# A change to a kernel

A Trainium2 kernel in raw Bass. Each change is traced through the code before it is run; then its result is given, and at the end why.

## The inputs

From the reference program:

~~~python
D_MODEL = 2048
BATCH = 1
SEQ = 512
DEPTH = 1
D_PLE = 256
RMS_EPS = 1e-6
POOL_WINDOWS = (2, 4, 8, 16)
N_POOL_GROUPS = 4
POOL_GROUP_DIM = 128
D_POOL = N_POOL_GROUPS * POOL_GROUP_DIM
N_HEADS = 12
QK_NOPE_DIM = 128
QK_ROPE_DIM = 64
QK_HEAD_DIM = QK_NOPE_DIM + QK_ROPE_DIM
V_HEAD_DIM = 128
Q_LORA_RANK = 512
KV_LORA_RANK = 512
D_ATTN = N_HEADS * V_HEAD_DIM
ROPE_THETA = 10000.0
Q_BLOCK = 128
D_MIX = D_POOL + D_ATTN
D_IN = D_POOL + Q_LORA_RANK + KV_LORA_RANK + QK_ROPE_DIM
PEER_HEADS = 8
PEER_N_KEYS = 128
PEER_N_EXPERTS = PEER_N_KEYS * PEER_N_KEYS
PEER_TOPK = 16
PEER_HALF_DIM = 128
PEER_QUERY_DIM = 2 * PEER_HALF_DIM
PEER_TOKEN_CHUNK = 128
PEER_V_SCALE = 0.5
kernel_name = "hymba_pool_mla_peer_block"
_drawn_inputs = setup_inputs
def setup_inputs(seed: int = 0) -> dict:
    key = jax.random.key(seed)
    ks = jax.random.split(key, 24)
    f32 = jnp.float32
    nrm = lambda k, shape, sc: jax.random.normal(k, shape, f32) * sc
    gain = lambda k, shape: 1.0 + 0.02 * jax.random.normal(k, shape, f32)
    L = DEPTH
    return {
        "x": jax.random.normal(ks[0], (BATCH, SEQ, D_MODEL), f32),
        "p": jax.random.normal(ks[1], (DEPTH, BATCH, SEQ, D_PLE), f32),
        "positions": jnp.broadcast_to(jnp.arange(SEQ, dtype=jnp.int32), (BATCH, SEQ)),
        "mix_norm_g": gain(ks[2], (L, D_MODEL)),
        "w_in": nrm(ks[3], (L, D_MODEL, D_IN), D_MODEL ** -0.5),
        "pool_w": nrm(ks[4], (L, N_POOL_GROUPS, POOL_GROUP_DIM, POOL_GROUP_DIM), POOL_GROUP_DIM ** -0.5),
        "pool_scale": gain(ks[5], (L, D_POOL)),
        "q_norm_g": gain(ks[6], (L, Q_LORA_RANK)),
        "w_uq": nrm(ks[7], (L, Q_LORA_RANK, N_HEADS * QK_HEAD_DIM), Q_LORA_RANK ** -0.5),
        "kv_norm_g": gain(ks[8], (L, KV_LORA_RANK)),
        "w_ukv": nrm(ks[9], (L, KV_LORA_RANK, N_HEADS * (QK_NOPE_DIM + V_HEAD_DIM)), KV_LORA_RANK ** -0.5),
        "w_o": nrm(ks[10], (L, D_MIX, D_MODEL), D_MIX ** -0.5),
        "ffn_norm_g": gain(ks[11], (L, D_MODEL)),
        "peer_wq": nrm(ks[12], (L, D_MODEL, PEER_HEADS * PEER_QUERY_DIM), D_MODEL ** -0.5),
        "peer_sub_keys": nrm(ks[13], (L, PEER_HEADS, 2, PEER_N_KEYS, PEER_HALF_DIM), PEER_HALF_DIM ** -0.5),
        "peer_u": nrm(ks[14], (L, PEER_N_EXPERTS, D_MODEL), D_MODEL ** -0.5),
        "peer_v": nrm(ks[15], (L, PEER_N_EXPERTS, D_MODEL), PEER_V_SCALE),
        "ple_norm_g": gain(ks[16], (L, D_MODEL)),
        "ple_w_gate": nrm(ks[17], (L, D_MODEL, D_MODEL), D_MODEL ** -0.5),
        "ple_w_proj": nrm(ks[18], (L, D_PLE, D_MODEL), D_PLE ** -0.5),
        "final_norm_g": gain(ks[19], (D_MODEL,)),
    }
def setup_inputs(seed=0):
    import zlib
    import numpy as np
    out = dict(_drawn_inputs(seed))
    spreads = {}
    factors = {'pool_scale': 18.488,
     'q_norm_g': 5.738,
     'kv_norm_g': 4.477,
     'ple_norm_g': 64.0,
     'final_norm_g': 8.472,
     'ffn_norm_g': 5.907}
    for name, (base, spread) in spreads.items():
        noise = np.random.default_rng([zlib.crc32(name.encode()), seed]).standard_normal(out[name].shape)
        drawn = base * np.exp(spread * noise) if base else spread * noise
        out[name] = __import__('jax').numpy.asarray(drawn.astype(out[name].dtype))
    for name, factor in factors.items():
        out[name] = (out[name] * factor).astype(out[name].dtype)
    return out
~~~

## The kernel

This version passes the check below. Parts that the changes do not touch are left out, as marked.

~~~python
from contextlib import ExitStack
import concourse.bass as bass
import numpy as np
from concourse import mybir
F32 = mybir.dt.float32
F32R = mybir.dt.float32r
BF16 = mybir.dt.bfloat16
U32 = mybir.dt.uint32
I32 = mybir.dt.int32
ALU = mybir.AluOpType
ACT = mybir.ActivationFunctionType
AX = mybir.AxisListType
P = 128
T = 512
D = 2048
DC = D // P
TC = T // P
# ... lines 18 to 23 left out
PH = 8
TOPK = 16
# ... lines 26 to 28 left out
HK = PH * TOPK
# ... lines 30 to 32 left out
TK = 42
# ... lines 34 to 46 left out
U_ALONE = U_WQ + 2 * PH + 2 * (PH - 1)
# ... lines 48 to 52 left out
U_PEER = U_WQ + 2 * PH + N_GROUPS
PER_GROUP = 7
N_PEER = PER_GROUP * N_GROUPS
U_PROJ = U_PEER + N_PEER
U_AHEAD = U_PEER + 1 + PER_GROUP
N_AHEAD = U_PROJ - U_AHEAD
U_GATE = U_PROJ + 2
C_IDENT, C_IOTA, C_MASK, C_DUP = 0, 128, 256, 384
C_GAIN = 512
G_MIX, G_FFN, G_PLE, G_FIN, G_Q, G_KV, G_POOL = (C_GAIN + o for o in (0, 16, 32, 48, 64, 68, 72))
N_GAIN = 76
TB = 32
N_TB = TW // TB
PUT_TB = P // TB
ONE_TB = N_TB - PUT_TB
OH = 8
# ... lines 69 to 76 stand in the diff
G_DOT = 15
KEPT_GROUPS = N_GROUPS - 1
KEPT = {1: 6, 3: 7}
def build_block(nc, x_t, p_t, positions, gains, consts, rope_cols, pool_inv, w_in, pool_w, w_head, w_v,
                w_o, w_q, keys, u_t, u_rows, v_t, v, w_proj, w_gate, out_t):
    ctx = ExitStack()
    with ctx:
        base = (nc.sbuf_base + 63) // 64 * 64
        h_dram = nc.dram_tensor("spilled_scores", (N_GROUPS, P, TW), F32, kind="Internal").ap()
        g_dram = nc.dram_tensor("gate_matrix", (N_TB, P, NK, TB), F32, kind="Internal").ap()
        def at(name, offset, shape, dtype=F32):
            return nc.alloc_sbuf_tensor_at(name, shape, dtype, offset=base + offset)
        K = 1024
# ... lines 90 to 93 left out
        h_at, one, two, rest = 40 * K, 72 * K, 136 * K, 200 * K
# ... lines 95 to 119 left out
        expert = at("expert", rest + 15 * K, [P, PH, TOPK], U32)
# ... lines 121 to 127 left out
        fold = at("fold", rest + 2 * K + 736, [P, TK])
        expert_c = at("expert_c", rest + 17 * K + 576, [P, PH, TOPK], U32)
# ... lines 130 to 151 left out
        key_p = at("key_p", two + 55 * K, [P, T])
        key_r = at("key_r", two + 57 * K, [P, T])
        pool_wt = at("pool_wt", two + 59 * K, [P, 4, P])
        dup = at("dup", two + 61 * K, [P, P])
        k_all = at("k_all", one, [P, 2 * PH, NK])
        q_f = [at(f"q_f{i}", one + (8 + 2 * i) * K, [P, T]) for i in range(2)]
        s_f = [at(f"s_f{i}", one + (12 + 2 * i) * K, [P, TC, NK]) for i in range(2)]
        s_cut = at("s_cut", one + 16 * K, [P, TC, NK])
        carrier = at("carrier", one + 54 * K, [P, 1])
        cand = at("cand", one + 18 * K, [P, TC, PAIRS_ALL])
        cand_cut = at("cand_cut", one + 18 * K + 2304, [P, TC, PAIRS_ALL])
# ... lines 163 to 168 stand in the diff
        sel = [at(f"sel{i}", one + (42 + 2 * i) * K, [P, TC, PH, TOPK]) for i in range(3)]
        pair_e = at("pair_e", one + 59 * K, [P, 2, TOPK])
        cell = at("cell", rest + 18 * K + 832, [P, PH, TOPK], U32)
        put_gate = at("put_gate", rest + 19 * K + 320, [P, PH, TOPK])
        t_v = [at(f"t_v{i}", one + 48 * K + 256 * i, [P, TC, TOPK]) for i in range(2)]
        t_i = [at(f"t_i{i}", one + 49 * K + 256 * i, [P, TC, TOPK], U32) for i in range(2)]
        b_v = at("b_v", one + 50 * K, [P, TC, TOPK])
        b_pos = at("b_pos", one + 50 * K + 256, [P, TC, TOPK], U32)
        pos_hl = at("pos_hl", one + 51 * K, [P, 2, TC * TOPK], U32)
        b_exp = at("b_exp", one + 52 * K, [P, TC, TOPK])
# ... lines 179 to 181 left out
        hk_ij = at("hk_ij", one, [P, N_OH, 2 * OH, RUN], BF16)
        hk_g = at("hk_g", one + 3584, [P, N_OH, 3 * OH, RUN], BF16)
        hk_gate = at("hk_gate", one + 8960, [P, N_OH * OH])
# ... lines 185 to 293 left out
        e_scaled, e_gelu, e_gated, e_hi, e_ready = (
            sem(f"e_{n}") for n in ("scaled", "gelu", "gated", "hi", "ready"))
# ... lines 296 to 302 left out
        row_in = [sem(f"row_in{i}") for i in range(4)]
        top_row_in = sem("top_row_in")
        row_done = sem("row_done")
        dots_gelu, mix_ready = sem("dots_gelu"), sem("mix_ready")
        acc_turned, acc_added = sem("acc_turned"), sem("acc_added")
        p_in = sem("p_in")
        p_hi, p_ready = sem("p_hi"), sem("p_ready")
        x3_hi_ready, x3_ready, h3_sq = (sem(f"x3_{n}") for n in ("hi", "ready", "sq"))
        proj_done, act_proj_out, dve_proj_out = sem("proj_done"), sem("act_proj_out"), sem("dve_proj_out")
        gate_pre, gate_sig, gate_mul, h_end = (sem(f"gate_{n}") for n in ("pre", "sig", "mul", "end"))
        end_sq = sem("end_sq")
# ... lines 314 to 320 stand in the diff
            return m if m or not par else GROUP
        def head_block(j):
            return j if j < HEAD_HALF else j - HEAD_HALF + 8
        def chunk(tensor, n):
            if isinstance(n, int):
                return tensor[:, n, :]
            return tensor[:, bass.ds(n, 1), :].rearrange("p a t -> p (a t)")
        def row_slot(k):
            return (k - TOP) % 2 if k < FRONT else (k - FRONT) % 4
        def row_loads(k):
            if k < FRONT:
                return (k - TOP) // 2 + 1
            return (k - FRONT) // 4 + 1 + (EARLY // 2 if row_slot(k) < 2 else 0)
# ... lines 334 to 389 left out
        def quarters_before(q):
            return (q + 1) * 4 * GATE_UNITS // N_OH
        def begun(i):
            return min(q for q in range(N_OH) if quarters_before(q) > 4 * i)
        def ended(i):
            return min(q for q in range(N_OH) if quarters_before(q) >= 4 * i + 4)
        block = ctx.enter_context(nc.Block())
        @block.sync
        def _(sp):
# ... lines 399 to 428 left out
            with sp.Fori(1, N_IN) as n:
# ... lines 430 to 446 left out
            with sp.Fori(0, DC) as n:
# ... lines 448 to 452 left out
            with sp.Fori(1, PH) as i:
# ... lines 454 to 456 left out
            def load_alone(e):
                load_unit(U_ALONE + e, packed(u_t, spilled(2 * (PH - 1) + e) if U_ALONE + e < U_PEER else U_ALONE + e - U_PEER))
            for e in range(PLAIN + 2):
                load_alone(e)
            def store_block(b, s):
                sp.wait_ge(g_out, min((TB // OH) * 2 * (b + 1), 2 * N_OH))
# ... lines 463 to 474 left out
            sp.wait_ge(gates_put, 16 * TOPK * PH)
# ... lines 476 to 492 left out
            def peer_group(g, par, first=False, last=False):
# ... lines 494 to 496 left out
                if not first and not last:
# ... lines 498 to 500 left out
                for q in range(4):
                    load_peer(g, 3 + q - (1 if last else 0), par, v_t, g * 4 + q, first=first)
                    if last and q == 1:
# ... lines 504 to 511 left out
            with sp.Fori(1, N_GROUPS // 2 - 1) as g2:
# ... lines 513 to 515 left out
            peer_group(N_GROUPS - 1, 1, last=True)
            for n in range(2):
                load_unit(U_PROJ + n, packed(w_proj, n))
            with sp.Fori(0, DC) as n:
# ... lines 520 to 526 left out
        def _(pe):
            def passes(out, blk, slot, m_hi, m_lo, first, last):
                pe.matmul(out, w_hi[slot][:, blk, :], m_hi, start=first, stop=False)
                pe.matmul(out, w_hi[slot][:, blk, :], m_lo, start=False, stop=False)
                return pe.matmul(out, w_lo[slot][:, blk, :], m_hi, start=False, stop=last)
# ... lines 532 to 577 left out
            with pe.Fori(0, 2) as i:
# ... lines 579 to 604 left out
            def turn_probs(hd, t):
# ... lines 606 to 608 left out
                elif t >= 2:
# ... lines 610 to 669 left out
            with pe.Fori(0, (HEADS - 2) // 2) as i:
# ... lines 671 to 684 left out
            with pe.Fori(1, DC // 2) as i:
# ... lines 686 to 727 left out
            with pe.Fori(2, PH) as hd:
                query_head(hd)
            def sparse_rows_b(i):
                pe.wait_ge(stage_b_ready, i + 1)
                if i < 2:
                    pe.wait_ge(g_out, 2 * N_OH)
# ... lines 734 to 738 left out
            def alone(e, quarter_done=None):
                spill(2 * (PH - 1) + e, e % 2, U_ALONE + e, (U_ALONE + e) % 2, quarter_done=quarter_done)
            def last_scores(quarter):
                if quarter == 1:
                    pe.wait_ge(s_ready, 2 * PH - 2)
                    key_scores(2 * PH - 1, 1)
# ... lines 745 to 747 left out
            pe.wait_ge(s_ready, 2 * PH - 1)
# ... lines 749 to 753 left out
            pe.wait_ge(topk_step, PER_TOPK * PH)
            pe.wait_ge(s_ready, 2 * PH)
# ... lines 756 to 777 left out
            def gate_unit(i):
                def quarter_done(quarter):
                    for q in range(N_OH):
# ... lines 781 to 783 left out
                if i < GATE_UNITS - 1:
                    spill(2 * (PH - 1) + e, e % 2, U_ALONE + e, (U_ALONE + e) % 2, quarter_done=quarter_done)
# ... lines 786 to 794 left out
            def fold_acc_b():
                for half in range(2):
                    pe.wait_ge(acc_added, 3 + half)
                    for c in range(DC // 2):
                        k = DC // 2 * half + c
                        mm = pe.matmul(bank[6 + half][:, c * TK:(c + 1) * TK], row_acc_b[:, k * P:(k + 1) * P],
                                       fold[:, :], start=True, stop=True)
# ... lines 802 to 808 left out
            def late_product(g, par, u, slot):
                half_in(u, 0)
                half_in(u, 1)
                for i, m in enumerate((0, 3, 1, 2)):
                    if i == 0:
                        pe.wait_ge(e_ready, GROUP * g + GROUP - 1)
                    elif i == 3:
# ... lines 816 to 823 left out
            def free_bank(g, q, c, keeping, first):
# ... lines 825 to 827 left out
                elif not first:
# ... lines 829 to 831 left out
            def second_product(g, par, q, u, slot, first=False, keeping=True, ends=False):
# ... lines 833 to 836 left out
                for c in range(4):
# ... lines 838 to 840 left out
                    elif not holds:
# ... lines 842 to 848 left out
            def peer_group(g, par, first=False, last=False, ends=False):
                keeping = not last
                for k, scaled in enumerate((g * GROUP, g * GROUP + 1, g * GROUP + 3)[:2 if last else 3]):
# ... lines 852 to 856 left out
                    if last:
# ... lines 858 to 862 left out
                for q in range(4):
                    k = 3 + q - (1 if last else 0)
                    u, slot = peer_unit(g, k), place(peer_unit(g, k), peer_slot(k, par))
                    if last and q == 0:
# ... lines 867 to 875 left out
            with pe.Fori(1, N_GROUPS // 2 - 1) as g2:
# ... lines 877 to 879 left out
            peer_group(N_GROUPS - 1, 1, last=True)
            pe.wait_ge(p_ready, 2)
            for n in range(DC):
                u, b = U_PROJ + n // 8, n % 8 * 2
# ... lines 884 to 887 left out
                elif 2 <= n < 6:
# ... lines 889 to 899 left out
            with pe.Fori(1, DC // 2 - 1) as i:
# ... lines 901 to 923 left out
        def _(act):
            def hi(u, slot, halves=(0, 1), n=8, ahead=0):
                slot = place(u, slot)
                for s in halves:
                    act.wait_ge(raw_loaded[s], 16 * u + (16 - 16 * ahead))
                    if s == 0 and not (isinstance(u, int) and u < 2):
                        act.wait_ge(weights_used, u - 1)
                    act.activation(w_hi[slot][:, 8 * s:8 * s + n, :], raw[s][:, 0:n, :], ACT.Copy)\
                       .then_inc(hi_ready, 1)
            def hi_peer(g, k, par, halves=(0, 1), first=False):
                u, slot = peer_unit(g, k), peer_slot(k, par)
                if first:
                    return hi(u, slot, halves)
# ... lines 937 to 951 left out
            for i in range(4):
                if i < 2:
                    hi(0, 0, halves=(i,))
                for c in range(4 * i, 4 * i + 4):
                    if c == 0:
                        act.wait_ge(x_first, 16)
                    elif c == 1 or c % 4 == 0:
# ... lines 959 to 961 left out
            hi(1, 1)
            for c in range(DC):
                if c == 8:
                    hi(2, 0)
                act.activation(sq_x[:, c, :], h[:, c, :], ACT.Square).then_inc(sq_ready, 1)
            hi(3, 1)
            hi(4, 0)
            std(0, rinv)
            hi(5, 1)
# ... lines 971 to 979 left out
            hi(6, 0)
# ... lines 981 to 983 left out
            with act.Fori(0, 2) as i:
                hi(2 * i + 7, 1)
                hi(2 * i + 8, 0)
            latent_sq(1)
            hi(11, 1)
            std(2, rinv_l)
            latent_hi(1)
            hi(12, 0)
            act.wait_ge(key_sum, 1)
            act.activation(key_r[:, :], bank[6][:, :], ACT.Copy).then_inc(key_ready, 1)
            hi(U_HEAD0, U_HEAD0 % 2, n=HEAD_HALF)
# ... lines 995 to 1016 left out
            def head(hd, slot, n=HEAD_HALF):
                u = hd + U_HEAD
                hi(u + 1, 1 - slot, n=n)
# ... lines 1020 to 1025 left out
            hi(U_V, U_V % 2)
            head_q(0)
            head_k(U_HEAD0)
            for n in range(1, N_V):
                hi(U_V + n, (U_V + n) % 2)
# ... lines 1031 to 1034 left out
            hi(U_HEAD + 1, (U_HEAD + 1) % 2, n=HEAD_HALF)
            head_exp(0)
            with act.Fori(0, (HEADS - 2) // 2) as i:
# ... lines 1038 to 1043 left out
            def residual_out(n, k):
                hi(n + U_WO + 1, (U_WO + 1 + k) % 2)
# ... lines 1046 to 1056 left out
            with act.Fori(1, DC // 2) as i:
# ... lines 1058 to 1074 left out
            hi(U_WQ + 1, (U_WQ + 1) % 2)
            std(3, rinv)
            hi(U_WQ + 2, U_WQ % 2)
# ... lines 1078 to 1089 left out
            def choice(i, turning=False):
                u = 4 * i + U_WQ - 2
                hi(u + 1, (U_WQ + 1) % 2)
# ... lines 1093 to 1097 left out
                hi(u + 2, U_WQ % 2)
# ... lines 1099 to 1104 left out
                hi(u + 3, (U_WQ + 1) % 2)
                score_out(2 * i, 0)
                hi(u + 4, U_WQ % 2)
# ... lines 1108 to 1113 left out
            with act.Fori(2, PH) as i:
                choice(i)
            score_out(2 * PH - 1, 1)
            for e in range(PLAIN):
                if e != PLAIN - 2:
                    hi(U_ALONE + e + 1, (U_ALONE + e + 1) % 2)
                if e == 3:
                    act.wait_ge(col_made, 1)
                    act.activation(rinv_col[:, :], bank[2][:, 0:4], ACT.Copy).then_inc(col_made, 1)
                    gates(PH - 1)
                spill(2 * (PH - 1) + e, e % 2, U_ALONE + e)
# ... lines 1125 to 1129 left out
                if e == 5:
                    def spread(i):
                        return bank[i][:, P:P + OH * N_OH].rearrange("p (q t) -> p q t", t=OH).unsqueeze(3)\
                            .to_broadcast([P, N_OH, OH, RUN])
                    act.wait_ge(hk_turned, 3)
                    act.activation(hk_gate[:, :], bank[2][:, P:P + OH * N_OH], ACT.Copy).then_inc(hk_ready, 1)
# ... lines 1136 to 1139 left out
                    act.wait_ge(topk_step, PER_TOPK * PH)
                    hi(U_ALONE + PLAIN - 1, (U_ALONE + PLAIN - 1) % 2, halves=(0,))
                    act.wait_ge(b_cleared, 2)
                    for q in range(SHARE):
                        if q == 2:
                            hi(U_ALONE + PLAIN - 1, (U_ALONE + PLAIN - 1) % 2, halves=(1,))
# ... lines 1146 to 1170 left out
            def hi_half(e, half):
                hi(U_ALONE + e, (U_ALONE + e) % 2, halves=(half,))
            def spill_alone(e):
                spill(2 * (PH - 1) + e, e % 2, U_ALONE + e)
            def g_free(b):
                if b == 0:
                    act.wait_ge(row_done, TOP)
# ... lines 1178 to 1192 left out
            for q in range(N_OH):
                gate_set(q)
            act.wait_ge(g_out, 2 * N_OH)
# ... lines 1196 to 1205 left out
                act.wait_ge(e_scaled, j + 1)
                act.activation(h_g[:, :, :], by_blocks(h_s), ACT.Gelu_apprx_tanh).then_inc(e_gelu, 1)
            def gated_hi(j, a):
                act.wait_ge(e_gated, j + 1)
                act.activation(by_blocks(a_hi[a]), h_a[:, :, :], ACT.Copy).then_inc(e_hi, 1)
            def activate(j, a):
                gelu(j)
                gated_hi(j, a)
            def third_hi(c):
                act.wait_ge(v_added, adds_before(N_GROUPS - 1) + c + 1)
# ... lines 1216 to 1221 stand in the diff
            def peer_group(g, par, first=False, last=False):
                p = g * GROUP + 1
                def between(k, j, a):
                    hi_peer(g, k, par, halves=(0,), first=first)
                    gelu(j)
                    hi_peer(g, k, par, halves=(1,), first=first)
                    gated_hi(j, a)
                if first:
                    act.wait_ge(row_done, FRONT)
                    hi_peer(g, 1, par, first=True)
                    act.wait_ge(g_stored[1], 16 * (ONE_TB // 2))
                    rows_stage_b(1)
                    act.wait_ge(g_done, 2 * N_OH)
# ... lines 1235 to 1244 left out
                if last:
                    activate(p + 2, a_slot(2, par))
                else:
                    between(3, p + 2, a_slot(2, par))
                    if first:
                        rows_evict_b(0)
                        rows_evict_b(1)
                        rows_stage_b(2)
                        rows_stage_b(3)
                    between(4, p + 3, a_slot(0, 1 - par))
                    if first:
                        rows_evict_b(2)
# ... lines 1257 to 1262 stand in the diff
                    elif q and not (first and q == 3):
                        hi_peer(g, 4 + q, par, first=first)
                    elif q:
                        hi_peer(1, 0, 1)
                    if last and q == 1:
# ... lines 1268 to 1278 stand in the diff
                peer_group(2 * g2, 0)
                peer_group(2 * g2 + 1, 1)
            peer_group(G_DOT - 1, 0)
            act.wait_ge(row_done, ALL_ROWS)
            act.activation(mix[:, :], dots[:, :], ACT.Gelu_apprx_tanh, scale=rinv_col[:, 0:1]).then_inc(dots_gelu, 1)
            act.activation(mix_b[:, :], dots_b[:, :], ACT.Gelu_apprx_tanh, scale=rinv_col[:, 2:3]).then_inc(dots_gelu, 1)
            peer_group(G_DOT, 1)
            with act.Fori(G_DOT // 2 + 1, N_GROUPS // 2 - 1) as g2:
                peer_group(2 * g2, 0)
# ... lines 1288 to 1298 stand in the diff
                if more:
                    hi(n + U_GATE + 1, (U_GATE + 1 + k) % 2, ahead=N_AHEAD)
                act.wait_ge(gate_pre, n + 1)
                act.activation(g_sig[:, :], g_pre[:, :], ACT.Sigmoid).then_inc(gate_sig, 1)
                if not more:
                    return
                alone()
                act.wait_ge(h_end, n + 1)
                act.activation(bank[2 + k][:, :], chunk(h, n), ACT.Square).then_inc(end_sq, 1)
            act.wait_ge(gate_pre, 1)
            act.activation(g_sig[:, :], g_pre[:, :], ACT.Sigmoid).then_inc(gate_sig, 1)
            act.wait_ge(h_end, 1)
            act.activation(bank[2][:, :], h[:, 0, :], ACT.Square).then_inc(end_sq, 1)
            with act.Fori(0, (DC - 2) // 2) as i:
# ... lines 1313 to 1318 left out
        def _(dve):
            def lo(u, slot, halves=(0, 1), n=8):
                slot = place(u, slot)
                for s in halves:
                    dve.wait_ge(hi_ready, 2 * u + s + 1)
                    dve.tensor_tensor(w_lo[slot][:, 8 * s:8 * s + n, :], raw[s][:, 0:n, :],
                                      w_hi[slot][:, 8 * s:8 * s + n, :].bitcast(F32), ALU.subtract)\
                       .then_inc(lo_ready, 1)
# ... lines 1327 to 1336 left out
            def inverse(k, buf, n):
                dve.wait_ge(stat_sum, k + 1)
                dve.tensor_scalar(buf[:, :], bank[7][:, :], 1.0 / n, EPS, ALU.mult, ALU.add).then_inc(stat_var, 1)
# ... lines 1340 to 1354 left out
            dve.tensor_reduce(fold[:, :], ident[:, 0:SHARE * TK].rearrange("p (q t) -> p t q", t=TK), AX.X, ALU.add)\
# ... lines 1356 to 1358 left out
            def add_squares(i):
                dve.wait_ge(sq_ready, 4 * i + 4)
                dve.tensor_reduce(x_acc[i][:, :], sq_x[:, 4 * i:4 * i + 4, :].rearrange("p c t -> p t c"), AX.X, ALU.add)\
# ... lines 1362 to 1371 left out
            for i in range(1, 4):
                dve.wait_ge(x_added, 3 + i)
                dve.tensor_tensor(x_acc[0][:, :], x_acc[0][:, :], x_acc[i][:, :], ALU.add).then_inc(x_added, 1)
# ... lines 1375 to 1392 left out
            rope_do(dve.tensor_scalar(turn[:, :], ang[:, :], 1 / two_pi, magic, ALU.mult, ALU.add))
            rope_do(dve.tensor_scalar(turn[:, :], turn[:, :], -magic, None, ALU.add))
            for c in (c1, c2, c3):
                rope_do(dve.scalar_tensor_tensor(ang[:, :], turn[:, :], -c, ang[:, :], ALU.mult, ALU.add))
            rope_do(dve.tensor_scalar(ang[:, :], ang[:, :], rope_c[:, 1:2], None, ALU.add))
            rope_do(dve.tensor_scalar(turn[:, :], ang[:, :], float(np.float32(np.pi)), -two_pi, ALU.is_gt, ALU.mult))
            rope_do(dve.tensor_tensor(ang[:, :], ang[:, :], turn[:, :], ALU.add))
# ... lines 1400 to 1416 left out
            with dve.Fori(0, 2) as i:
# ... lines 1418 to 1483 left out
            with dve.Fori(0, (HEADS - 2) // 2) as i:
# ... lines 1485 to 1492 left out
            def acc_add(a, n, b, squares):
                dve.wait_ge(squares, n + 1)
                dve.wait_ge(acc_step, ACC * a + n + 1)
                dve.tensor_tensor(acc[:, :], acc[:, :], bank[b][:, :], ALU.add).then_inc(acc_step, 1)
            acc_clear()
            dve.wait_ge(x_again, 64)
            with dve.Fori(0, DC // 2) as i:
                for k in range(2):
# ... lines 1501 to 1503 left out
                    dve.tensor_tensor(chunk(h, n), bank[k][:, :], chunk(h, n), ALU.add).then_inc(h_ready, 1)
# ... lines 1505 to 1513 left out
            def step_by_step(done):
                k = [0]
                def step(ins, max_next=False):
                    k[0] += 1
                    ins.then_inc(topk_step, 1)
                    if max_next:
                        before_max(topk_step, done + k[0])
                    else:
                        dve.wait_ge(topk_step, done + k[0])
                return step, k
# ... lines 1524 to 1527 left out
            def top16(step, values, index, src, cut, n, mid=lambda: None, late=lambda: None):
                for t in range(TC):
                    ins = dve.max(values[:, t, 0:8], src[:, t, 0:n])
                step(ins, max_next=True)
# ... lines 1532 to 1534 left out
                step(ins, max_next=True)
# ... lines 1536 to 1538 left out
                step(ins, max_next=True)
# ... lines 1540 to 1542 left out
                step(ins)
            def half_topk(step, n, p, late=lambda: None):
                before_max(s_ready, n + 1)
                top16(step, t_v[p], t_i[p], s_f[p], s_cut, NK, late=late)
                step(dve.tensor_copy(t_if[p][:, :, :], t_i[p][:, :, :]))
            def best_pairs(step, **more):
                runs = [P, TC, FULL, TOPK]
                dve.tensor_tensor(cand[:, :, FULL * TOPK:PAIRS_ALL], t_v[0][:, :, FULL:TOPK],
                                  t_v[1][:, :, 0:1].to_broadcast([P, TC, TOPK - FULL]), ALU.add)
                step(dve.tensor_tensor(cand[:, :, 0:FULL * TOPK].rearrange("p t (a b) -> p t a b", b=TOPK),
                                       t_v[0][:, :, 0:FULL].unsqueeze(3).to_broadcast(runs),
                                       t_v[1][:, :, :].unsqueeze(2).to_broadcast(runs), ALU.add),
                     max_next=True)
                top16(step, b_v, b_pos, cand, cand_cut, PAIRS_ALL, **more)
            def keys_and_gates(step, hd, between=lambda: None):
# ... lines 1558 to 1561 left out
                step(dve.tensor_scalar(pos_hl[:, 1, :], flat, 15, None, ALU.bitwise_and))
                step(dve.scalar_tensor_tensor(low_over[:, :], flat, float(FULL * TOPK), pos_hl[:, 1, :], ALU.is_ge, ALU.mult))
                def in_runs(tile):
                    return tile.unsqueeze(2).to_broadcast([P, TC * TOPK, RUN])
                dve.tensor_tensor(pos_b[:, 0, :, :], in_runs(pos_hl[:, 0, :]), in_runs(low_over[:, :]), ALU.add)
                step(dve.tensor_tensor(pos_b[:, 1, :, :], in_runs(pos_hl[:, 1, :]), in_runs(low_over[:, :]), ALU.subtract))
                runs = [P, TC * TOPK, TOPK // RUN, RUN]
                for p in range(2):
                    dve.tensor_tensor(pick[p][:, :, :].rearrange("p k (a r) -> p k a r", r=RUN),
                                      pos_b[:, p, :, :].unsqueeze(2).to_broadcast(runs),
                                      ranks[:, None, :].to_broadcast([P, TC * TOPK, TOPK])
                                      .rearrange("p k (a r) -> p k a r", r=RUN), ALU.is_equal)\
                       .then_inc(pick_ready, 1)
                dve.wait_ge(pick_ready, 2 * hd + 2)
                for p in range(2):
                    ins = dve.tensor_tensor(
                        picked[p][:, :, :].rearrange("p (t k) m -> p t k m", t=TC),
# ... lines 1579 to 1584 stand in the diff
                def chosen(i):
                    if isinstance(hd, int):
                        return sel[i][:, :, hd, :]
                    return sel[i][:, :, bass.ds(hd, 1), :].rearrange("p t a k -> p t (a k)")
                def of_head(tensor):
                    if isinstance(hd, int):
                        return tensor[:, hd, :]
# ... lines 1592 to 1598 stand in the diff
                                       ALU.mult))
                i_of, j_of = chosen(0), chosen(1)
                dve.scalar_tensor_tensor(of_head(expert), i_of[:, TCD, :], float(NK), j_of[:, TCD, :], ALU.mult, ALU.add)
                dve.scalar_tensor_tensor(of_head(expert_c), i_of[:, TCD - 1, :], float(NK), j_of[:, TCD - 1, :],
                                         ALU.mult, ALU.add)
                dve.scalar_tensor_tensor(pair_e[:, 0, :], j_of[:, 0, :], float(NK * TB),
                                         rope_c[:, 2:3].to_broadcast([P, TOPK]), ALU.mult, ALU.add)
                step(dve.tensor_scalar(pair_e[:, 1, :], i_of[:, 0, :], float(TB), None, ALU.mult))
                step(dve.tensor_tensor(of_head(cell), pair_e[:, 0, :], pair_e[:, 1, :], ALU.add))
            lo(U_WQ + 1, (U_WQ + 1) % 2)
# ... lines 1609 to 1620 left out
            def top_dot(k):
                if isinstance(k, int) and k == 0:
                    dve.wait_ge(rows_out, 4)
                dve.wait_ge(top_row_in, 16 * k + 16)
                dve.scalar_tensor_tensor(top_row[:, :], top_row[:, :], 1.0, x_rows[:, :], ALU.mult, ALU.mult,
                                         accum_out=column(dots, k)).then_inc(row_done, 1)
            def choose_head(i):
                u = 4 * i + U_WQ - 2
                step, k = step_by_step(PER_TOPK * (i - 1))
                half_topk(step, 2 * i - 2, 0, late=lo_half(u + 2, even, 0))
                lo(u + 2, even, halves=(1,))
                query_out(2 * i, 0, u)
                half_topk(step, 2 * i - 1, 1)
                lo(u + 3, odd)
                best_pairs(step, mid=lo_half(u + 4, even, 0), late=lo_half(u + 4, even, 1))
                query_out(2 * i + 1, 1, u + 2)
                if not isinstance(i, int):
                    top_dot(i - 2)
                keys_and_gates(step, i - 1, between=lo_half(u + 5, odd, 0))
                lo(u + 5, odd, halves=(1,))
# ... lines 1641 to 1647 stand in the diff
            lo(U_ALONE + 2, even, halves=(1,))
# ... lines 1649 to 1655 stand in the diff
            dve.tensor_copy(gate_rows[:, :], sel[2][:, TCD, :, :].rearrange("p h k -> p (h k)"))
            def row_dot(k, b, loads, part_b=False):
                dve.wait_ge(row_in[b], 16 * loads)
                got = early_row[b] if isinstance(k, int) and k < FRONT and not part_b else row[b]
                dve.scalar_tensor_tensor(got[:, :], got[:, :], 1.0, (x_rows_b if part_b else x_rows)[:, :],
                                         ALU.mult, ALU.mult,
                                         accum_out=column(dots_b if part_b else dots, k)).then_inc(row_done, 1)
            def row_mix(k, b, loads, before, part_b=False):
                to = row_acc_b if part_b else row_acc
                dve.wait_ge(row_in[b], 16 * loads)
# ... lines 1666 to 1670 left out
                dve.scalar_tensor_tensor(to[:, :], row[b][:, :], column(mix_b if part_b else mix, k), to[:, :],
                                         ALU.mult, ALU.add).then_inc(row_done, 1)
            def early_dot(e):
                k = TOP + e
# ... lines 1675 to 1678 left out
            def split_gates():
# ... lines 1680 to 1683 left out
                for part in range(2):
                    dve.tensor_tensor(gates_left, gates_left, first_of(part), ALU.subtract).then_inc(hk_split, 1)
                    dve.wait_ge(hk_split, 2 * part + 1)
                    dve.tensor_copy(hk_g[:, :, OH * (part + 1):OH * (part + 2), :],
                                    gates_left.unsqueeze(3).to_broadcast([P, N_OH, OH, RUN])).then_inc(hk_split, 1)
                    dve.wait_ge(hk_split, 2 * part + 2)
            def one_hots(q, s):
# ... lines 1691 to 1697 left out
                for part in range(3):
                    ins = dve.tensor_tensor(one_g[s][:, OH * part:OH * (part + 1), :, :], one_ij[s][:, 0:OH, :, :],
# ... lines 1700 to 1705 left out
                lo(U_ALONE + e, (U_ALONE + e) % 2, halves=(half,))
            lo(U_ALONE + 7, (U_ALONE + 7) % 2, halves=(0,))
            one_hots(0, 0)
            lo(U_ALONE + 7, (U_ALONE + 7) % 2, halves=(1,))
            lo(U_ALONE + 8, U_ALONE % 2, halves=(0,))
            early_dot(2)
            lo(U_ALONE + 8, U_ALONE % 2, halves=(1,))
            one_hots(1, 1)
            for q in range(N_OH):
                for i in range(GATE_UNITS):
# ... lines 1716 to 1722 stand in the diff
                    one_hots(q + 2, q % 2)
            def scale(j, m, par, n, u=None, b=None):
                if m == GROUP - 1:
                    dve.wait_ge(h_in[par], 16 * n + 16)
                    dve.tensor_tensor(by_quarters(h_s), h_pre[par][:, :, :], by_quarters(rinv), ALU.mult)\
                       .then_inc(e_scaled, 1)
                    return
                dve.wait_ge(weights_used, u + 1)
                dve.tensor_tensor(h_s[:, :], bank[b][:, 0:TW], rinv[:, 0:TW], ALU.mult).then_inc(e_scaled, 1)
            def gate(j, m, par, n):
# ... lines 1733 to 1742 left out
            def add_acc(i):
                dve.wait_ge(acc_turned, i + 1)
                hc = h[:, 4 * i:4 * i + 4, T - P:T]
                dve.tensor_tensor(hc, bank[6 + i % 2][:, :].rearrange("p (c k) -> p c k", k=P), hc, ALU.add)\
                   .then_inc(acc_added, 1)
            def add_acc_b():
                for half in range(2):
                    dve.wait_ge(acc_turned, 5 + half)
                    hc = h[:, DC // 2 * half:DC // 2 * (half + 1), TD:TD + TK]
                    dve.tensor_tensor(hc, bank[6 + half][:, 0:DC // 2 * TK].rearrange("p (c k) -> p c k", k=TK), hc, ALU.add)\
                       .then_inc(acc_added, 1)
            def peer_group(g, g2, par, first=False, last=False, rows=lambda position: None):
                ends = g == KEPT_GROUPS - 1
                p = g * GROUP + 1
                def lo_half(k, s):
                    if last and k == 6:
                        lo(U_PROJ, U_PROJ % 2, halves=(s,))
                    elif first and k == 7:
# ... lines 1761 to 1770 left out
                if first:
                    lo_half(1, 0)
                    lo_half(1, 1)
                    dve.wait_ge(g_done, 2 * N_OH)
# ... lines 1775 to 1792 left out
                if last:
# ... lines 1794 to 1801 left out
                if last:
                    add_acc(2)
                    add_acc(3)
                keeping = not last
                def add_v(q, c):
# ... lines 1807 to 1810 left out
                    else:
                        dve.wait_ge(weights_used, peer_unit(g, 3 + q - (1 if last else 0)) + 1)
                    hc = h[:, 4 * q + c, 0:TD]
                    out = bank[KEPT[q] if keeping and kept(q, c) else 2 + c]
                    dve.tensor_tensor(hc, out[:, 0:TD], hc, ALU.add).then_inc(v_added, 1)
                for q in range(4):
                    k = 4 + q - (1 if last else 0)
                    chained = q == 0 and not last
# ... lines 1819 to 1823 left out
                    if last and q == 1:
                        add_acc_b()
                    if last and q == 2:
# ... lines 1827 to 1835 left out
                            dve.wait_ge(g_first, 16)
                            dve.wait_ge(g_stored[0], 16 * ((ONE_TB + 1) // 2))
                        gated_lo(p + 3, 0, 1 - par)
                    elif q == 2:
                        rows(9)
                    elif q == 1:
                        rows(7)
                    elif q == 3:
                        rows(11)
                    add_v(q, 2)
                    add_v(q, 3)
# ... lines 1847 to 1852 stand in the diff
                    dve.tensor_tensor(pt_lo[:, c, :], pt[:, c, :], pt_hi[:, c, :].bitcast(F32), ALU.subtract)\
                       .then_inc(p_ready, 1)
            def third_lo(c):
                dve.wait_ge(x3_hi_ready, c + 1)
# ... lines 1857 to 1862 stand in the diff
            def in_group(g, op_a, op_b):
                def row_at(position):
                    if position not in row_positions(g):
                        return
                    n = row_positions(g).index(position)
                    if n in a_places(g):
                        op_a(a_places(g).index(n))
                    else:
                        op_b(b_places(g).index(n))
                return row_at
# ... lines 1873 to 1897 left out
                peer_group(g, g // 2, g % 2, rows=dots_of(g))
            for g in range(G_DOT, N_GROUPS - 1):
                peer_group(g, g // 2, g % 2, rows=mixes_of(g))
            acc_clear()
            peer_group(N_GROUPS - 1, N_GROUPS // 2 - 1, 1, last=True)
            def proj_out(n):
                if n % 8 == 7:
                    dve.wait_ge(weights_used, U_PROJ + n // 8 + 1)
                else:
                    dve.wait_ge(proj_done, n + 1 - n // 8)
# ... lines 1908 to 1921 stand in the diff
            def gate_out(n, k, more=True):
                if more:
                    lo(n + U_GATE + 1, (U_GATE + 1 + k) % 2)
                dve.wait_ge(weights_used, n + U_GATE + 1)
                dve.tensor_tensor(g_pre[:, :], bank[k][:, :], rinv[:, :], ALU.mult).then_inc(gate_pre, 1)
                dve.wait_ge(gate_sig, n + 1)
                dve.tensor_tensor(g_mul[:, :], g_sig[:, :], chunk(proj, n), ALU.mult).then_inc(gate_mul, 1)
                dve.wait_ge(gate_mul, n + 1)
                dve.tensor_tensor(chunk(h, n), chunk(h, n), g_mul[:, :], ALU.add).then_inc(h_end, 1)
                if not isinstance(n, int) or n < DC - 1:
                    acc_add(2, n, 2 + k, end_sq)
            gate_out(0, 0, more=False)
            with dve.Fori(0, (DC - 2) // 2) as i:
# ... lines 1935 to 1937 left out
            dve.tensor_scalar(neg_max[:, :], bank[6][:, 0:2 * TC:2], 1.0 / D, EPS, ALU.mult, ALU.add)
# ... lines 1939 to 1942 left out
            dve.scalar_tensor_tensor(row_sum[:, :], bank[7][:, 0:2 * TC:2], 1.0 / D, neg_max[:, :], ALU.mult, ALU.add)\
# ... lines 1944 to 1955 left out
        def _(pool):
# ... lines 1957 to 1962 left out
            for g, w in enumerate(WINDOWS):
# ... lines 1964 to 1967 left out
                for e in range(g + 1):
                    s = 2 ** e
                    win_do(pool.tensor_tensor(win[i][:, s:T], src[:, s:T], src[:, 0:T - s], ALU.add))
# ... lines 1971 to 1981 left out
            with pool.Fori(1, HEADS // 2) as i:
# ... lines 1983 to 1985 left out
            def put_gate_of(hd, k):
                if k == 0:
                    pool.wait_ge(topk_step, PER_TOPK * (hd + 1))
                    if hd:
                        pool.wait_ge(gates_put, 16 * TOPK * hd)
                pool.indirect_dma_start(g_dram.rearrange("b j i t -> (b j i t)").unsqueeze(1),
                                        bass.IndirectOffsetOnAxis(ap=cell[:, hd, k:k + 1], axis=0),
                                        put_gate[:, hd, k:k + 1], None, compute_op=ALU.add)\
                    .then_inc(gates_put, 16)
            def load_row(n, index=None, table=None):
                b = row_slot(n)
                into = (early_row if n < FRONT else row)[b]
                if n < FRONT:
                    before = n - 2 if n >= TOP + 2 else -1
                elif n < FRONT + 4:
# ... lines 2001 to 2015 left out
                        k = first_b(g) + b_places(g).index(n)
                        index = expert_b[:, k:k + 1]
                    load_row(first_place(g) + n, index, table)
            pool.wait_ge(zeros_stored, 16 * 2 * PUT_TB)
            def load_top(k):
                if k:
                    pool.wait_ge(row_done, k)
                pool.indirect_dma_start(top_row[:, :], None, u_rows,
                                        bass.IndirectOffsetOnAxis(ap=expert[:, k // TOPK, k % TOPK:k % TOPK + 1], axis=0))\
                    .then_inc(top_row_in, 16)
# ... lines 2026 to 2032 stand in the diff
                        pool.wait_ge(weights_used, U_SPARE)
                        load_row(TOP)
                    if hd == PH - 2 and k == TOPK // 2 + 2:
                        load_row(TOP + 1)
            for k in range(2, EARLY):
                for j in range(2):
                    put_gate_of(PH - 1, 2 * k - 4 + j)
                load_row(TOP + k)
            for k in range(2 * EARLY - 4, TOPK):
                put_gate_of(PH - 1, k)
            pool.wait_ge(row_done, FRONT)
            pool.wait_ge(g_done, 2 * N_OH)
# ... lines 2045 to 2071 left out
def kernel(x, p, positions, mix_norm_g, w_in, pool_w, pool_scale, q_norm_g, w_uq, kv_norm_g, w_ukv, w_o,
# ... lines 2073 to 2082 left out
    arrays = {
# ... lines 2084 to 2097 left out
        "keys": a(peer_sub_keys)[0].reshape(2 * PH, NK, P).transpose(2, 0, 1),
# ... lines 2099 to 2113 left out
~~~

## The check

Each version is built for the chip and then run in the instruction-level simulator with its race detector on. The run must end, and the outputs must be finite and agree with the reference within bounds. A version can fail by a data race, a semaphore race, a deadlock, NaN or inf, wrong values, a read of memory that it has not written, or a refusal by the build. The simulator fills memory that was never written with NaN and refuses most reads of bytes that still belong to an earlier tile. The race detector takes semaphore waits and drains, with what follows from them, as order. Queue order serves between TensorE's matmuls and transposes, except in the row-tile case below; on another engine it does not order a compute instruction's write after an earlier compute instruction's read, whatever the distance. It also counts as data races, when nothing orders them, two engines on one PSUM bank and 32-partition quadrant, reads included; two matmuls from different row tiles of one tiling mode into one bank and quadrant; and two Pool instructions in which different Q7 cores both read or both write the same 16 partitions, the cores being counted from each operand's start partition. A wait on an engine's compute instruction covers its earlier compute instructions. Most reads of SBUF or PSUM bytes last written under another tensor's name are refused, padding included.

## Change 1, to the kernel above

~~~diff
--- before.py
+++ after.py
@@ -69,8 +69,8 @@
 N_OH = -(-(TD - P) // OH)
 RUN = 4
 ROWS = HK
-TOP = 7
-EARLY = 8
+TOP = 5
+EARLY = 10
 FRONT = TOP + EARLY
 ROWS_B = -(-HK // SHARE)
 ALL_ROWS = ROWS + ROWS_B
@@ -163,6 +163,7 @@
         low_over = at("low_over", one + 51 * K + 512, [P, TC * TOPK], U32)
         pick = [at(f"pick{i}", one + (23 + 2 * i) * K, [P, TC * TOPK, TOPK], BF16) for i in range(2)]
         picked = [at(f"picked{i}", one + (27 + 2 * i) * K, [P, TC * TOPK, TOPK], BF16) for i in range(2)]
+        picked_both = at("picked_both", one + 27 * K, [P, 2 * TC * TOPK, TOPK], BF16)
         pos_b = at("pos_b", one + 31 * K, [P, 2, TC * TOPK, RUN], BF16)
         ranks = at("ranks", one + 32 * K, [P, TOPK], BF16)
         top_row = at("top_row", one + 33 * K, [P, D])
@@ -314,7 +315,7 @@
         col_var, col_std, col_inv, diag_ready = (sem(n) for n in ("col_var", "col_std", "col_inv", "diag_ready"))
         fin_ready = sem("fin_ready")
         out_stored = sem("out_stored")
-        PER_TOPK = 24
+        PER_TOPK = 25
         ROPE_STEPS = 11
         ACC = DC + 1
         def a_slot(m, par):
@@ -1216,6 +1217,7 @@
                 act.wait_ge(acc_added, 6)
                 act.activation(x2_hi[:, c, :], h[:, c, :], ACT.Copy,
                                scale=gain[:, G_PLE - C_GAIN + c:G_PLE - C_GAIN + c + 1]).then_inc(x3_hi_ready, 1)
+            def third_sq(c):
                 if c >= 2:
                     act.wait_ge(acc_step, ACC + c)
                 act.activation(sq_h[c % 2][:, :], h[:, c, :], ACT.Square).then_inc(h3_sq, 1)
@@ -1257,6 +1259,8 @@
                         rows_evict_b(3)
                 for q in range(4):
                     if last and q == 3:
+                        for c in range(4, 8):
+                            third_hi(c)
                         hi(U_PROJ, U_PROJ % 2, ahead=N_AHEAD)
                     elif last:
                         hi_peer(g, 3 + q, par)
@@ -1268,11 +1272,10 @@
                         act.wait_ge(p_in, 16)
                         for c in range(2):
                             act.activation(pt_hi[:, c, :], pt[:, c, :], ACT.Copy).then_inc(p_hi, 1)
-                    if last and q:
-                        for c in range(2 * q - 2, 2 * q if q < 3 else DC):
+                    if last and 0 < q < 3:
+                        for c in range(2 * q - 2, 2 * q):
                             third_hi(c)
-                            if c == 9:
-                                hi(U_PROJ + 1, (U_PROJ + 1) % 2, ahead=N_AHEAD)
+                            third_sq(c)
             peer_group(0, 0, first=True)
             peer_group(1, 1)
             with act.Fori(1, G_DOT // 2) as g2:
@@ -1288,11 +1291,22 @@
                 peer_group(2 * g2 + 1, 1)
             peer_group(N_GROUPS - 2, 0)
             peer_group(N_GROUPS - 1, 1, last=True)
+            third_hi(8)
+            third_hi(9)
+            hi(U_PROJ + 1, (U_PROJ + 1) % 2, ahead=N_AHEAD)
             for n in range(0, DC, 2):
                 if n == 8:
                     hi(U_GATE, U_GATE % 2, ahead=N_AHEAD)
                 act.wait_ge(proj_done, n + 1 - n // 8)
                 act.activation(proj[:, n, :], bank[n % 8][:, :], ACT.Copy).then_inc(act_proj_out, 1)
+                if n < 6:
+                    third_hi(n + 10)
+                    third_hi(n + 11)
+                elif n >= 8:
+                    third_sq(n - 4)
+                    third_sq(n - 3)
+            for c in range(12, DC):
+                third_sq(c)
             hi(U_GATE + 1, (U_GATE + 1) % 2, ahead=N_AHEAD)
             std(4, rinv)
             def gate_out(n, k, more=True):
@@ -1579,6 +1593,11 @@
                         pick[p][:, :, :].rearrange("p (t k) m -> p t k m", t=TC),
                         t_if[p][:, :, :].unsqueeze(2).to_broadcast([P, TC, TOPK, TOPK]), ALU.mult)
                 step(ins)
+                def fold(n):
+                    return dve.tensor_tensor(picked_both[:, :, 0:n], picked_both[:, :, 0:n], picked_both[:, :, n:2 * n],
+                                             ALU.add)
+                step(fold(TOPK // 2))
+                fold(TOPK // 4)
                 dve.wait_ge(gate_exp, hd + 1)
                 step(dve.tensor_reduce(b_sum[:, :], b_exp[:, :, :], AX.X, ALU.add))
                 step(dve.reciprocal(b_inv[:, :], b_sum[:, :]))
@@ -1592,7 +1611,7 @@
                     return tensor[:, bass.ds(hd, 1), :].rearrange("p a k -> p (a k)")
                 between()
                 for p in range(2):
-                    dve.tensor_reduce(chosen(p), picked[p][:, :, :].rearrange("p (t k) m -> p t k m", t=TC),
+                    dve.tensor_reduce(chosen(p), picked[p][:, :, 0:TOPK // 4].rearrange("p (t k) m -> p t k m", t=TC),
                                       AX.X, ALU.add)
                 dve.tensor_tensor(of_head(put_gate), b_exp[:, 0, :], b_inv[:, 0:1].to_broadcast([P, TOPK]), ALU.mult)
                 step(dve.tensor_tensor(chosen(2), b_exp[:, :, :], b_inv[:, :].unsqueeze(2).to_broadcast([P, TC, TOPK]),
@@ -1641,7 +1660,9 @@
                 assert k[0] == PER_TOPK
             choose_head(1)
             dve.wait_ge(rows_out, 4)
-            with dve.Fori(2, PH) as i:
+            with dve.Fori(2, TOP + 2) as i:
+                choose_head(i)
+            for i in range(TOP + 2, PH):
                 choose_head(i)
             step, k = step_by_step(PER_TOPK * (PH - 1))
             half_topk(step, 2 * PH - 2, 0, late=lo_half(U_ALONE + 2, even, 0))
@@ -1649,7 +1670,6 @@
             half_topk(step, 2 * PH - 1, 1)
             lo(U_ALONE + 3, odd)
             best_pairs(step, mid=lo_half(U_ALONE + 4, even, 0), late=lo_half(U_ALONE + 4, even, 1))
-            top_dot(TOP - 1)
             keys_and_gates(step, PH - 1, between=lo_half(U_ALONE + 5, odd, 0))
             assert k[0] == PER_TOPK
             lo(U_ALONE + 5, odd, halves=(1,))
@@ -1716,7 +1736,7 @@
                     for half in range(2):
                         if min(begun(i) + 1 + half, N_OH - 1) == q:
                             lo_half_of(PLAIN + i + 1, half)
-                for k, at_set in ((3, 1), (4, 7), (5, 15), (6, N_OH - 2), (7, N_OH - 1)):
+                for k, at_set in ((3, 1), (4, 5), (5, 9), (6, 13), (7, 17), (8, N_OH - 2), (9, N_OH - 1)):
                     if at_set == q:
                         early_dot(k)
                 if q + 2 < N_OH:
@@ -1847,6 +1867,8 @@
                     if last and q:
                         for c in range(2 * q - 2, 2 * q):
                             third_lo(c)
+                            if c < 4:
+                                third_sum(c)
             def pt_low():
                 for c in range(2):
                     dve.wait_ge(p_hi, c + 1)
@@ -1857,6 +1879,7 @@
                 dve.scalar_tensor_tensor(x2_lo[:, c, :], h[:, c, :],
                                          gain[:, G_PLE - C_GAIN + c:G_PLE - C_GAIN + c + 1],
                                          x2_hi[:, c, :].bitcast(F32), ALU.mult, ALU.subtract).then_inc(x3_ready, 1)
+            def third_sum(c):
                 dve.wait_ge(h3_sq, c + 1)
                 dve.wait_ge(acc_step, ACC + c + 1)
                 dve.tensor_tensor(acc[:, :], acc[:, :], sq_h[c % 2][:, :], ALU.add).then_inc(acc_step, 1)
@@ -1908,14 +1931,18 @@
                 dve.tensor_copy(proj[:, n, :], bank[n % 8][:, :]).then_inc(dve_proj_out, 1)
             for c in range(6, DC):
                 third_lo(c)
+                if c == 9:
+                    lo(U_PROJ + 1, (U_PROJ + 1) % 2)
                 if c in (9, 11, 13):
                     proj_out(c - 8)
-                if c == 9:
-                    lo(U_PROJ + 1, (U_PROJ + 1) % 2)
             proj_out(7)
             lo(U_GATE, U_GATE % 2)
             for n in range(9, DC, 2):
                 proj_out(n)
+                third_sum(n - 5)
+                third_sum(n - 4)
+            for c in range(12, DC):
+                third_sum(c)
             lo(U_GATE + 1, (U_GATE + 1) % 2)
             inverse(4, rinv, D)
             acc_clear()
@@ -2026,7 +2053,7 @@
             for hd in range(PH - 1):
                 for k in range(TOPK):
                     put_gate_of(hd, k)
-                    if k == 0:
+                    if k == 0 and hd < TOP:
                         load_top(hd)
                     if hd == PH - 2 and k == TOPK // 2:
                         pool.wait_ge(rows_out, 4)
~~~

### Trace

1. Hunks in order.
- `TOP` 7 to 5, `EARLY` 8 to 10; `FRONT` stays 15. Touches `row_slot`, `row_loads`, `row_done`, `row_in`.
- New tensor `picked_both` at `one + 27 * K`, `[P, 128, 16]` bf16.
- `PER_TOPK` 24 to 25; touches every `topk_step` wait.
- ScalarE: `third_hi` split, the Square into `sq_h[c % 2]` becomes `third_sq` (`acc_step`, `h3_sq`).
- ScalarE last group: `third_hi(4..7)` moved before `hi(U_PROJ)`.
- ScalarE last group: q = 1, 2 run `third_hi`/`third_sq` for c = 0..3.
- ScalarE after the groups: `third_hi(8..15)`, `third_sq(4..15)` interleaved with the `proj` copies.
- VectorE: `fold(8)` as a step, `fold(4)` without one, on `picked_both`.
- VectorE: `tensor_reduce` reads `picked[p][:, :, 0:4]`.
- VectorE: `Fori(2, 7)`, then `choose_head(7)` with an int.
- `top_dot(TOP - 1)` removed.
- `early_dot` schedule extended to k = 3..9.
- VectorE: `third_sum(c)` for c < 4 in the last group.
- `third_lo` split, `third_sum` holds the `acc` add.
- `lo(U_PROJ + 1)` before `proj_out(1)`; `third_sum(4..15)` placed later.
- Pool: `load_top(hd)` only for hd < 5.

2. Bytes of `picked_both`. `picked[i]` is `[P, 64, 16]` bf16: 64 × 16 × 2 = 2048 B. `picked[0]` covers 27K to 29K, `picked[1]` 29K to 31K. `picked_both` is 128 × 16 × 2 = 4096 B, 27K to 31K. It overlays exactly the two tensors and ends where `pos_b` begins at 31K. No space is added.

3. Who writes those bytes before `fold(8)` reads them? The writer is the loop `ins = dve.tensor_tensor(picked[p][:, :, :].rearrange(...), pick[p]..., t_if[p]..., ALU.mult)`, for p = 0, 1, closed by `step(ins)`. It writes all 4096 B under the names `picked0` and `picked1`. The next instruction is `fold(TOPK // 2)`: `tensor_tensor(picked_both[:, :, 0:8], picked_both[:, :, 0:8], picked_both[:, :, 8:16], ALU.add)`. Both inputs carry the name `picked_both`. No printed line writes `picked_both` before this: the name is new in this diff and its only uses are inside `fold`. The order is sound, since `step(ins)` waits on `topk_step`, but the names differ. The check states that most reads of bytes last written under another tensor's name are refused. `picked_both` is a separate `alloc_sbuf_tensor_at`, not a view or bitcast of `picked[p]`. The first occurrence is `choose_head(1)`, which calls `keys_and_gates(step, 0, ...)`. This read is refused at head 0 on every schedule.

4. The read back has the same defect in reverse. After the folds, columns 0:8 were last written as `picked_both`; `tensor_reduce(chosen(p), picked[p][:, :, 0:4]...)` reads them as `picked0`/`picked1`. It lies after step 3 in VectorE's stream.

5. Ordering around the folds. `fold(8)` is followed by a `topk_step` wait, so `fold(4)` reads completed data. `fold(4)` has no increment; the next `step(dve.tensor_reduce(b_sum...))` waits on a later VectorE instruction, and a wait covers the earlier ones. The reduce of `picked[p]` comes after that. The next head's write of `picked[p]` follows the step on `chosen(2)`, which covers the reduces. No race arises here.

6. Legality and values of the folds. The operands are bf16 SBUF on VectorE starting at partition 0, with slices at 0, 16 and 8 bytes, all element aligned. Each row of 16 is a one-hot times an index below 128, so each add has at most one nonzero term and bf16 holds it exactly. 16 folds to 8, then 4, and the reduce sums the 4. Whether the builder objects to a bf16 add output is not shown; it is an elementwise add, not an accumulation. The local name `fold` shadows the SBUF tensor `fold` only inside `keys_and_gates`; `fold_acc_b` and the early `tensor_reduce(fold[:, :]...)` are in other scopes.

7. Step count. One `step` is added, 24 + 1 = 25, matching `PER_TOPK` and the asserts. Waits such as `PER_TOPK * (hd + 1)` and `PER_TOPK * PH` = 200 scale. Do ScalarE's `gates(...)` waits use an offset inside a head? Those lines are left out.

8. Top rows. `Fori(2, 7)` gives i = 2..6 and `top_dot(0..4)`; `choose_head(7)` has an int and skips it. That is five dots, `row_done` reaching 5 = `TOP`. Before the change i = 2..7 gave 0..5 and the removed call gave 6. The removed call carried only `top_row_in >= 112`, which no longer applies. Pool loads hd = 0..4: `load_top(4)` waits `row_done >= 4`, given by `top_dot(3)` at i = 5; `top_dot(4)` waits `top_row_in >= 80`, the fifth load. Rows k < 5 use `expert[:, 0, k]`, written at head 0. The counts agree.

9. Early rows. k = 5..14, slot `(k - 5) % 2`; `row_loads(5)` = 1, `row_loads(14)` = 5, and `EARLY // 2` = 5 loads per slot matches `row_loads(15)` = 6. `early_dot(2)` and k = 3..9 are printed; 0 and 1 are left out. Pool: k = 2..9 puts gates 0..15 of head 7, and `range(16, 16)` is empty, so all sixteen are issued. `load_row(14)` has `before = 12`, the dot of `early_dot(7)` at q = 17. Gates 14 and 15 (k = 9) precede that load but follow `load_row(13)`, which depends on `early_dot(6)` at q = 13. Does SP's `gates_put >= 2048` block anything before q = 13? That wait sits after `store_block` and the lines between are left out. The value of `N_OH` is also not printed, so whether q = 17 exists is not decided here.

10. Tail, ScalarE against VectorE. `ACC` = 17. `third_sq(c)` for c ≥ 2 waits `acc_step >= 17 + c`, reached by `third_sum(c - 2)`, which frees `sq_h[c % 2]`. `third_sum(c)` waits `h3_sq >= c + 1`. In the last group VectorE runs `third_sum(0), (1)` at q = 1, `(2), (3)` at q = 2, and only `third_lo(4), (5)` at q = 3. ScalarE's `third_hi(4..7)` needs `v_added` through c = 7, given at VectorE's q = 1. `third_hi(8), (9)` need q = 2 adds. `third_hi(10..15)` at n = 0, 2, 4 follow `proj_done` 1, 3, 5. `proj_done >= 1` needs `lo(U_PROJ)` at VectorE's q = 3, which needs `hi(U_PROJ)`, issued after `third_hi(7)`. No cycle shows.

11. Later tail. n = 8: `third_sq(4)` waits 21, given by `third_sum(2)`; `third_sq(5)` waits 22, `third_sum(3)`. n = 10: `third_sq(6)` waits 23, `third_sum(4)`, which follows `proj_out(9)`. n = 14: `third_sq(10), (11)` need `third_sum(8), (9)` after `proj_out(13)`. c = 12..15 alternate with `third_sum(10..13)`. `third_sq(c)` reads `h[:, c, :]` after `third_hi(c)` has waited for `v_added` and `acc_added`. The last write of `h` in `gate_out` follows `third_sum(15)`, which waits `h3_sq >= 16`. TensorE's bank-free waits for the projection are left out.

12. Weighing. Steps 5, 8, 10 and 11 close on printed lines; step 9 leaves points open in unprinted lines, all later than head 0. Step 3 is certain on every schedule and comes at the first `keys_and_gates`, ahead of step 4 and of the early rows and the tail. The forecast is a refused read: `fold(TOPK // 2)` reads as `picked_both` bytes last written as `picked0` and `picked1`.

Verdict before the run: it reads memory that it has not written, or goes out of bounds (chance of passing: 10 in 100).

### Result

The version read memory that it had not written, or went out of bounds.

~~~text
RuntimeError: Attempt to read data for sbuf tensor picked_both_134 (id: 91) accessed memory that's potentially conflicting with
  - picked0_132 (line 88, 
~~~

## Trying a fix

Step 3 already found it: `picked_both_134` in the message is the operand of `fold(TOPK // 2)`, and `picked0_132` the tensor that the multiply wrote. The message is cut after `line 88`. Step 4's read back has the same slip. One name must serve the multiply, folds and reduces.

~~~diff
--- before.py
+++ after.py
@@ -163,5 +163,4 @@
         low_over = at("low_over", one + 51 * K + 512, [P, TC * TOPK], U32)
         pick = [at(f"pick{i}", one + (23 + 2 * i) * K, [P, TC * TOPK, TOPK], BF16) for i in range(2)]
-        picked = [at(f"picked{i}", one + (27 + 2 * i) * K, [P, TC * TOPK, TOPK], BF16) for i in range(2)]
         picked_both = at("picked_both", one + 27 * K, [P, 2 * TC * TOPK, TOPK], BF16)
         pos_b = at("pos_b", one + 31 * K, [P, 2, TC * TOPK, RUN], BF16)
@@ -1590,5 +1589,5 @@
                 for p in range(2):
                     ins = dve.tensor_tensor(
-                        picked[p][:, :, :].rearrange("p (t k) m -> p t k m", t=TC),
+                        picked_both[:, p * TC * TOPK:(p + 1) * TC * TOPK, :].rearrange("p (t k) m -> p t k m", t=TC),
                         pick[p][:, :, :].rearrange("p (t k) m -> p t k m", t=TC),
                         t_if[p][:, :, :].unsqueeze(2).to_broadcast([P, TC, TOPK, TOPK]), ALU.mult)
@@ -1612,5 +1611,7 @@
                 between()
                 for p in range(2):
-                    dve.tensor_reduce(chosen(p), picked[p][:, :, 0:TOPK // 4].rearrange("p (t k) m -> p t k m", t=TC),
+                    dve.tensor_reduce(chosen(p),
+                                      picked_both[:, p * TC * TOPK:(p + 1) * TC * TOPK, 0:TOPK // 4]
+                                      .rearrange("p (t k) m -> p t k m", t=TC),
                                       AX.X, ALU.add)
                 dve.tensor_tensor(of_head(put_gate), b_exp[:, 0, :], b_inv[:, 0:1].to_broadcast([P, TOPK]), ALU.mult)
~~~

The multiply, both folds and both reduces now use `picked_both`, rows 0 to 63 and 64 to 127, on the same 4096 bytes, so neither read crosses names. Space, the 25 steps and the waits stay. The risks are a left-out use of `picked`, and a fault that this one hid in the early rows or in the longer life of `sq_h` in the tail. The printed counts close there, so a pass is more likely than not. Chance of passing: 77 in 100.

The patched version passed the check.

The run confirms that one name for the multiply, folds and reduces satisfies the check, and that no left-out line needed `picked`. The patch only quiets the check: bytes, instructions and waits stay the same, and nothing of the change is given up. "The printed counts close there" goes too far: `N_OH` and TensorE's projection waits rest on left-out lines. The patched version was not run on a chip.

## Why change 1 failed

The check's rule decides it: most reads of bytes last written under another tensor's name are refused, this VectorE `tensor_tensor` read among them, even when a wait orders it. In `keys_and_gates`, the kernel before the change wrote and read these bytes only as `picked[p]`. Only the checker objects: the bytes are written, and `step(ins)` waits on `topk_step` before the fold reads them, so by the code a chip reads the right data (not run).

The trace in hindsight. The forecast was right. Step 3 decided it, on the byte overlay of step 2. Steps 2 and 3 hold. Step 12 overstated the rest: it says step 11 closes on printed lines and names only step 9 as open, yet step 11 left out TensorE's waits. Steps 7, 9 and 11 rested on left-out lines (ScalarE's `gates` waits, what precedes SP's printed `gates_put` wait, and `N_OH`, TensorE's projection waits), and step 6 left the builder's view of a bf16 add open, although the kernel before the change already adds into the bf16 `pos_b`. The patched version keeps the early rows, the waits, the step count and the tail as change 1 has them, and its folds still write their sums as bf16, so those doubts close for the simulator, not for the chip.

To carry over. When a change allocates a new SBUF tensor over bytes already owned by other tensors, check which name last wrote those bytes before each read, in both directions. Slices of one allocation keep a single name.
